# A change to a kernel

A Trainium2 kernel in raw Bass. Each change is traced through the code before it is run; then its result is given, and at the end why.

## The inputs

From the reference program:

~~~python
D_MODEL = 1024
BATCH = 1
SEQ = 512
DEPTH = 2
CHUNK = 64
D_FF = 2816
SSD_WIDTH = D_MODEL // 2
SSD_HEAD_DIM = 64
SSD_HEADS = SSD_WIDTH // SSD_HEAD_DIM
SSD_GROUPS = 2
SSD_STATE = 64
SSD_CONV = 4
SSD_CONV_DIM = SSD_WIDTH + 2 * SSD_GROUPS * SSD_STATE
HG_WIDTH = D_MODEL - SSD_WIDTH
HG_HEADS = 8
HG_VAL_HEAD = HG_WIDTH // HG_HEADS
HG_KEY_HEAD = 64
HG_KEY_DIM = HG_HEADS * HG_KEY_HEAD
HG_CHUNK = 16
D_MIX = SSD_WIDTH + HG_WIDTH
D_PROJ = SSD_WIDTH + SSD_CONV_DIM + SSD_HEADS + 2 * HG_KEY_DIM + 2 * HG_WIDTH
NORM_EPS = 1e-6
kernel_name = "hymba_ssd_hgrn2_macaron_trunk"
_drawn_inputs = setup_inputs
def setup_inputs(seed: int = 0) -> dict:
    key = jax.random.key(seed)
    ks = jax.random.split(key, 24)
    f32 = jnp.float32
    def nrm(k, shape, fan_in):
        return jax.random.normal(k, shape, f32) * (fan_in ** -0.5)
    def gain(k, shape):
        return 1.0 + 0.05 * jax.random.normal(k, shape, f32)
    u = jax.random.uniform(ks[11], (DEPTH, SSD_HEADS), f32)
    dt0 = jnp.exp(u * (jnp.log(0.1) - jnp.log(0.001)) + jnp.log(0.001))
    dt_bias = dt0 + jnp.log(-jnp.expm1(-dt0))
    return {
        "x": jax.random.normal(ks[0], (BATCH, SEQ, D_MODEL), f32),
        "ffn1_norm": gain(ks[1], (DEPTH, D_MODEL)),
        "ffn1_w_gate": nrm(ks[2], (DEPTH, D_MODEL, D_FF), D_MODEL),
        "ffn1_w_up": nrm(ks[3], (DEPTH, D_MODEL, D_FF), D_MODEL),
        "ffn1_w_down": nrm(ks[4], (DEPTH, D_FF, D_MODEL), D_FF),
        "mix_norm": gain(ks[5], (DEPTH, D_MODEL)),
        "w_in": nrm(ks[6], (DEPTH, D_MODEL, D_PROJ), D_MODEL),
        "ssd_conv_w": nrm(ks[7], (DEPTH, SSD_CONV, SSD_CONV_DIM), SSD_CONV),
        "ssd_conv_b": 0.02 * jax.random.normal(ks[8], (DEPTH, SSD_CONV_DIM), f32),
        "ssd_dt_bias": dt_bias,
        "ssd_a_log": jnp.log(jax.random.uniform(ks[9], (DEPTH, SSD_HEADS), f32, 1.0, 16.0)),
        "ssd_d": gain(ks[10], (DEPTH, SSD_HEADS)),
        "ssd_norm_w": gain(ks[12], (DEPTH, SSD_WIDTH)),
        "hg_lb_logits": 0.5 * jax.random.normal(ks[13], (DEPTH, HG_KEY_DIM), f32),
        "hg_norm_w": gain(ks[14], (DEPTH, HG_VAL_HEAD)),
        "w_out": nrm(ks[15], (DEPTH, D_MIX, D_MODEL), D_MIX),
        "ffn2_norm": gain(ks[16], (DEPTH, D_MODEL)),
        "ffn2_w_gate": nrm(ks[17], (DEPTH, D_MODEL, D_FF), D_MODEL),
        "ffn2_w_up": nrm(ks[18], (DEPTH, D_MODEL, D_FF), D_MODEL),
        "ffn2_w_down": nrm(ks[19], (DEPTH, D_FF, D_MODEL), D_FF),
        "final_norm": gain(ks[20], (D_MODEL,)),
    }
def setup_inputs(seed=0):
    import zlib
    import numpy as np
    out = dict(_drawn_inputs(seed))
    spreads = {}
    factors = {'ssd_conv_b': 2.851}
    for name, (base, spread) in spreads.items():
        noise = np.random.default_rng([zlib.crc32(name.encode()), seed]).standard_normal(out[name].shape)
        drawn = base * np.exp(spread * noise) if base else spread * noise
        out[name] = __import__('jax').numpy.asarray(drawn.astype(out[name].dtype))
    for name, factor in factors.items():
        out[name] = (out[name] * factor).astype(out[name].dtype)
    return out
~~~

## The kernel

This version passes the check below. Parts that the changes do not touch are left out, as marked.

~~~python
import numpy as np
import concourse.bass as bass
from concourse import mybir
from concourse.alu_op_type import AluOpType as ALU
from contextlib import ExitStack
F32 = mybir.dt.float32
F32R = mybir.dt.float32r
I32 = mybir.dt.int32
ACT = mybir.ActivationFunctionType
AX = mybir.AxisListType
P = 128
DEPTH = 2
T = 512
TC = T // P
D = 1024
KD = D // P
FF = 2816
NJ = FF // P
# ... lines 19 to 28 left out
NS = 4
BW = KD * P
UP_BLOCKS = 2 * NJ
DN_PIECES = [(0, 8), (8, 15), (15, 22)]
DN_BLOCKS = KD * len(DN_PIECES)
PROJ = ([("f", 0), ("f", 1), ("f", 2), ("f", 3), ("q", 0)]
# ... lines 35 to 37 left out
NPROJ = len(PROJ)
AT = {kp: n for n, kp in enumerate(PROJ)}
# ... lines 40 to 45 left out
for _n, (_kind, _) in enumerate(PROJ):
# ... lines 47 to 57 left out
W = FFN2 + UP_BLOCKS + DN_BLOCKS
assert W % NS == 0 and MIX0 % NS == 0 and FFN2 % NS == 0
LAST_BLOCK = {n: MIX0 + i for i, (n, _, _) in enumerate(PBLOCKS)}
VALUES0 = MIX0 + PBLOCKS.index((-1, 0, 2))
assert VALUES0 + VALUES - 1 == LAST_BLOCK[-1]
WN = 0
CW = WN + 3 * KD
CB = CW + 6 * 4
SN = CB + 6
DC = SN + NP
HN = DC + NP
DTB = HN + 1
ALOG = DTB + 1
NIN = ALOG + 1
LB = NIN
OLB = LB + NP
# ... lines 74 to 80 stand in the diff
         + [x for p in range(NP) for x in (("cv", p), ("z", p))] + [("g", 1), ("g", 2), ("g", 3)])
DVE_STEPS = 167
CONVS = ["B", "C", 0, 1, 2, 3]
class Event:
    def __init__(self, sem, per=0, before=0, credit=0):
        self.sem, self.per, self.first = sem, per, before + credit + 1
    def upto(self, l, k):
        return l * self.per + (k + self.first)
class Steps:
    def __init__(self, eng, sem):
        self.eng, self.sem, self.base, self.n = eng, sem, 0, 0
    def did(self, ins):
        ins.then_inc(self.sem, 1)
# ... lines 94 to 100 stand in the diff
            return at.enter_context(nc.sbuf_tensor(name, shape, dt))
        def ev(name, per=0, before=0, credit=0):
            return Event(ctx.enter_context(nc.semaphore(name)), per, before, credit)
        par = sb("par", [P, NCOL])
        par_all = sb("par_all", [P, DEPTH, NCOL])
        first = sb("first", [P, KD])
        lg = sb("lg", [P, DEPTH, NP])
        lt = sb("lt", [P, 3, NP])
        spare = sb("spare", [1, 1])
        rt = sb("rt", [P, TC])
# ... lines 111 to 121 left out
        hhi = sb("hhi", [P, KD, T], F32R)
# ... lines 123 to 127 left out
        raw = sb("raw", [P, NS, BW])
        whi = sb("whi", [P, NS, BW], F32R)
        wlo = sb("wlo", [P, NS, BW], F32R)
# ... lines 131 to 134 left out
        sq = sb("sq", [P, T])
        g2 = sb("g2", [P, 2, T])
        u2 = sb("u2", [P, 2, T])
        ident = sb("ident", [P, P])
# ... lines 139 to 141 left out
        def place(name, shape, kib, dt=F32, start=0):
            assert start + kib * 1024 + 4 * int(np.prod(shape[1:])) <= REGION, name
            return nc.alloc_sbuf_tensor_at(name, shape, dt, offset=base + start + int(kib * 1024))
        ahi = place("ahi", [P, NJ, T], 0, F32R)
        alo = place("alo", [P, NJ, T], 44, F32R)
        stage = place("stage", [P, TC, D], 0)
# ... lines 148 to 161 left out
        e1 = [put(f"e1_{i}", [P, T], kib) for i, kib in enumerate((12, 50))]
        e2 = [put(f"e2_{i}", [P, T], kib) for i, kib in enumerate((14, 52))]
        e4 = [put(f"e4_{i}", [P, T], kib) for i, kib in enumerate((16, 54))]
        t1 = put("t1", [P, T], 30)
        kdt = put("kdt", [P, TC, P], 20)
        w1 = [put(f"w1_{i}", [P, T], kib) for i, kib in enumerate((18, 56))]
# ... lines 168 to 171 left out
        e3 = [put(f"e3_{i}", [P, T], kib) for i, kib in enumerate((42, 60))]
        ks = put("ks", [P, T], 44)
        hs = put("hs", [P, TC - 1, HALF], 46)
        dch, to_q, to_k, f1, f2 = (put(name, [P, NP * TC, CT], 47 + 0.5 * i)
                                   for i, name in enumerate(("dch", "to_q", "to_k", "f1", "f2")))
# ... lines 177 to 190 left out
        olo = [put(f"olo{p}", [P, T], kib, F32R) for p, kib in enumerate((40, 2, 60, 58))]
        eh = u2
        ps = ctx.enter_context(nc.psum_tensor("ps", [P, 8, T], F32))
        def bank(i):
            return ps[:, i, :]
        def in_tiles(ap):
            return ap.rearrange("p (c t) -> p c t", c=TC)
        DOWN, NORM = 4, 6
# ... lines 199 to 216 stand in the diff
        x_sum = ev("x_sum", 3 * KD, KD)
        norm_sum = ev("norm_sum", 3)
        norm_rms = ev("norm_rms", 3)
        norm_spread = ev("norm_spread", 3)
        g_out = ev("g_out", 2 * NJ, credit=2)
        u_out = ev("u_out", 2 * NJ, credit=2)
        silu_g = ev("silu_g", 2 * NJ)
        hid = ev("hid", 2 * NJ)
        hid_high = ev("hid_high", 2 * NJ)
        hid_low = ev("hid_low", 2 * NJ)
        dve_step = ctx.enter_context(nc.semaphore("dve_step"))
        proj_out = ev("proj_out", NPROJ, credit=3)
        tanh = ev("tanh", len(TANHS))
        tanh_used = ev("tanh_used", len(TANHS), credit=2)
# ... lines 231 to 292 left out
        ssd_high = ev("ssd_high", NP)
        ssd_low = ev("ssd_low", NP)
        out_turned = ev("out_turned")
        out_act = ev("out_act")
        out_dve = ev("out_dve")
# ... lines 298 to 311 stand in the diff
                    sp.dma_start(dst, src).then_inc(full[q].sem, 16)
                def ffn(wb, up, dn, i0):
                    with sp.Fori(0, UP_BLOCKS // NS - i0) as i:
                        for q in range(NS):
                            load(wb + NS * i0 + NS * i + q, q, raw[:, q, :], up[l, NS * i + q])
                    for m in range(KD):
                        for s, (j0, j1) in enumerate(DN_PIECES):
                            w = wb + UP_BLOCKS + 3 * m + s
                            load(w, w % NS, raw[:, w % NS, 0:(j1 - j0) * P], dn[l, m, :, j0 * P:j1 * P])
                ffn(0, up1, dn1, 1)
                for i, (n, k0, k1) in enumerate(PBLOCKS):
                    w = MIX0 + i
                    if n == AT["dt", 0]:
                        load(w, w % NS, raw[:, w % NS, :].rearrange("p (k m) -> p k m", k=KD)[:, :, 0:8],
                             dtw[l])
                    elif n < 0:
                        load(w, w % NS, raw[:, w % NS, :], mix[l, mix_row(n, k0)])
                    else:
                        load(w, w % NS, raw[:, w % NS, 0:(k1 - k0) * P],
                             mix[l, mix_row(n), :, k0 * P:k1 * P])
                for m in range(KD):
                    w = OUT0 + m
                    load(w, w % NS, raw[:, w % NS, :], mix[l, MIX_ROWS + m])
# ... lines 335 to 347 stand in the diff
                ins.then_inc(consts.sem, 1)
                pool.wait_ge(consts.sem, n)
            made(pool.memset(ident[:], 0.0), 1)
            made(pool.affine_select(out=ident[:], in_=ident[:], compare_op=ALU.not_equal, fill=1.0, base=0,
                                    pattern=[[-1, P]], channel_multiplier=1), 2)
            made(pool.memset(ones[:], 1.0), 3)
            made(pool.memset(causal[:], 1.0), 4)
            made(pool.affine_select(out=causal[:], in_=causal[:], compare_op=ALU.is_ge, fill=0.0, base=0,
                                    pattern=[[1, P]], channel_multiplier=-1), 5)
            made(pool.memset(keep16[:], 1.0), 6)
            made(pool.memset(keep16[:, 0:T:CH], 0.0), 7)
# ... lines 359 to 388 stand in the diff
                    act.wait_ge(full[q].sem, 16 * ((w - q) // NS + l * (W // NS)) + 16)
                    act.wait_ge(blk.sem, blk.upto(l, w - NS))
                    act.activation(whi[:, q, :], raw[:, q, :], ACT.Copy).then_inc(high.sem, 1)
                def hi_i(wb, i, q):
                    act.wait_ge(full[q].sem, 16 * (wb // NS + 1) + 16 * i + l * (16 * W // NS))
                    act.wait_ge(blk.sem, blk.upto(l, wb + q - NS) + NS * i)
                    act.activation(whi[:, q, :], raw[:, q, :], ACT.Copy).then_inc(high.sem, 1)
                def ffn(c, wb, k0, gain0):
                    def hidden(i, first):
                        for jj in range(2):
                            k = NJ * c + jj
                            if first:
                                hi_i(wb + NS, i, 2 * jj)
                            act.wait_ge(g_out.sem, g_out.upto(l, k) + 2 * i)
                            act.activation(g2[:, jj, :], g2[:, jj, :], ACT.Silu).then_inc(silu_g.sem, 1)
                            if not first:
                                hi_i(wb + NS, i, 2 * jj)
                            act.wait_ge(hid.sem, hid.upto(l, k) + 2 * i)
                            act.activation(ahi[:, 2 * i + jj, :], u2[:, jj, :], ACT.Copy).then_inc(hid_high.sem, 1)
                            hi_i(wb + NS, i, 2 * jj + 1)
                    hidden(0, True)
                    with act.Fori(1, NJ // 2) as i:
                        hidden(i, False)
                    for m in range(KD):
                        w = wb + UP_BLOCKS + 3 * m
                        hi(w + NS)
                        hi(w + 1 + NS)
                        residual(l, k0 + m, par[:, gain0 + m:gain0 + m + 1])
                        hi(w + 2 + NS)
                act.wait_ge(par_set.sem, par_set.upto(l, 0))
                ffn(0, 0, 0, WN)
                def ready(e, k=0):
                    act.wait_ge(e.sem, e.upto(l, k))
                def do(e, out, in_, f, **kw):
                    act.activation(out, in_, f, **kw).then_inc(e.sem, 1)
                def do_tanh(kind, src):
                    i = TANHS.index(kind)
                    ready(tanh_used, i - 2)
                    do(tanh, th[:, i % 2, :], src, ACT.Tanh)
                def conv_src(t):
                    return {"B": bf[:], "C": cf[:]}[t] if isinstance(t, str) else xs[:, t % 2, :]
                def conv_start(t, n):
                    i = {"B": CONV_B, "C": CONV_C}.get(t, t)
                    ready(proj_out, n)
                    do(conv_first, conv_src(t), xr[:, 0:T], ACT.Identity,
                       scale=par[:, CW + 4 * i:CW + 4 * i + 1], bias=par[:, CB + i:CB + i + 1])
                def conv_tanh(t):
                    ready(conv, CONVS.index(t))
                    do_tanh(("cv", t), conv_src(t))
                def plain_tanh(kind, p):
                    ready(proj_out, AT[kind, p])
                    do_tanh((kind, p), g2[:, 0, :])
                def hg_exps(p):
                    ready(dist, 2 * p)
                    do(hexp, e2[p % 2][:], e1[p % 2][:], ACT.Exp, scale=-1.0)
# ... lines 444 to 447 left out
                def keys_copy(p):
                    ready(turned, p)
                    do(kd_tok, kdt[:, 0:TC - 1, :].rearrange("p c n -> p (c n)"), bank(3)[:, 0:T - P], ACT.Copy)
                def values_copy():
                    ready(blk, LAST_BLOCK[-1])
                    for c in range(TC):
                        do(v_tok, vt[:, c, :], bank(4 + c), ACT.Copy, scale=rt[:, c:c + 1])
                def hg_out(p):
                    ready(o_done, p)
                    do(o_out, km[:, p, :], bank(7), ACT.Square)
                    do(o_out, b[:, p, :], bank(7), ACT.Copy)
                def ssd_sq(p):
# ... lines 460 to 462 left out
                    do(y_sq, sqb[:] if p % 2 else sq[:], y2[:, p % 3, :], ACT.Square)
                def ssd_exps(p):
# ... lines 465 to 472 left out
                    for h in range(2):
                        k = 2 * p + h
                        for c in range(TC):
                            do(seg, lm[:, h, c * P:(c + 1) * P], in_tiles(bank(4 + h))[:, c, :], ACT.Relu,
                               scale=-1.0, bias=dts[:, 1, c, k:k + 1])
                    for h in range(2):
                        k = 2 * p + h
                        ready(seg, TC * k + TC - 1)
                        do(seg_exp, lm[:, h, :], lm[:, h, :], ACT.Exp, scale=-1.0)
                    if p:
                        ssd_sq(p - 1)
                def ssd_hi(p):
                    ready(ssd_y, p)
                    do(ssd_high, shi[:, p, :], y2[:, p % 3, :], ACT.Copy)
                def hg_hi(p):
                    ready(hg_y, p)
                    do(hg_high, ohi[:, p, :], b[:, p, :], ACT.Copy)
                def gate_log(p):
                    ready(f_gate, p)
                    do(f_log, b[:, p, :], b[:, p, :], ACT.Ln, scale=par[:, OLB + p:OLB + p + 1],
                       bias=par[:, LB + p:LB + p + 1])
                def keep_up(n):
                    for i, (nn, _, _) in enumerate(PBLOCKS):
                        if nn == n:
                            hi(MIX0 + i + NS)
                for n, (kind, pr) in enumerate(PROJ):
                    keep_up(n)
                    if kind == "f":
                        ready(proj_out, n)
                        do(f_exp, km[:, pr, :], g2[:, pr % 2, :], ACT.Exp, scale=-1.0)
                    if n == 2:
                        do(cleared, sm[:].rearrange("p a h t -> p (a h t)"),
                           keep16[:, 0:1].to_broadcast([P, 4 * T]), ACT.Copy)
# ... lines 506 to 521 left out
                    if kind == "q" and pr:
                        plain_tanh("q", pr)
                    if kind in ("B", "C"):
                        conv_start(kind, n)
# ... lines 526 to 530 left out
                    if n == AT["C", 0]:
# ... lines 532 to 534 left out
                        do(b_tok, bt[:].rearrange("p c n -> p (c n)"), bank(4), ACT.Copy)
                        conv_tanh("C")
                        hg_exps(3)
                    if kind == "dt":
# ... lines 539 to 549 left out
                    if kind == "xs":
                        conv_start(pr, n)
                        conv_tanh(pr)
                    if kind == "z":
# ... lines 554 to 559 left out
                    if kind == "g" and pr:
# ... lines 561 to 564 left out
                            ssd_sq(3)
                        hg_hi(pr)
                ssd_hi(2)
                ssd_hi(3)
                for m in range(KD):
                    hi(OUT0 + m + NS)
# ... lines 571 to 581 stand in the diff
            did, settle = own.did, own.settle
            tt, ts, stt = dve.tensor_tensor, dve.tensor_scalar, dve.scalar_tensor_tensor
            def rsqrt(e, rms, parts, src, scale):
                n, dst = src.shape[1], rms[:]
                ms, tmp = ntn[:, 0, 0:n], ntn[:, 1, 0:n]
                did(ts(ms, src, scale, EPS, ALU.mult, ALU.add))
# ... lines 588 to 602 left out
                settle()
                did(dve.tensor_copy(parts[:, 0, :], dst))
                settle()
                tt(parts[:, 1, :], dst, parts[:, 0, :].bitcast(F32), ALU.subtract).then_inc(e.sem, 1)
            def residual(l, k, gain, update):
# ... lines 608 to 617 stand in the diff
                else:
                    dve.wait_ge(x_sum.sem, x_sum.upto(l, k - 1))
                    tt(acc[:], acc[:], sq[:], ALU.add).then_inc(x_sum.sem, 1)
            def norm(l, ph):
                dve.wait_ge(norm_sum.sem, norm_sum.upto(l, ph))
                rsqrt(norm_rms, rt, rt2, bank(NORM)[:, 0:TC], 1.0 / D)
# ... lines 624 to 633 stand in the diff
                did(tt(lt[:, 0, :], lt[:, 0, :], lg[:, d, :], ALU.max))
            settle()
            tt(lg[:], lg[:], lt[:, 0:1, :].to_broadcast([P, DEPTH, NP]), ALU.subtract).then_inc(lg_max.sem, 1)
            did(ts(par_all[:, :, CW:SN], par_all[:, :, CW:SN], 0.5, None, ALU.mult))
            dve.wait_ge(lg_exp.sem, 2)
            did(ts(par_all[:, :, NEGA:NEGA + 1], par_all[:, :, NEGA:NEGA + 1], -1.0, None, ALU.mult))
            did(dve.tensor_copy(lt[:, 0, :], lg[:, 0, :]))
            for d in range(1, DEPTH):
                settle()
                did(tt(lt[:, 0, :], lt[:, 0, :], lg[:, d, :], ALU.add))
# ... lines 644 to 646 left out
            did(tt(lg[:], lg[:], lt[:, 1:2, :].to_broadcast([P, DEPTH, NP]), ALU.mult))
            settle()
            did(dve.tensor_copy(lt[:, 2, :], lg[:, 0, :]))
            for d in range(DEPTH):
                settle()
                if d:
                    did(tt(lt[:, 2, :], lt[:, 2, :], lg[:, d, :], ALU.add))
                    settle()
                did(tt(par_all[:, d, LB:LB + NP], lt[:, 2, :], lg[:, 0, :], ALU.subtract))
# ... lines 656 to 669 stand in the diff
            ahead = own.n
            with dve.Fori(0, DEPTH) as l:
                own.base, own.n = l * DVE_STEPS + ahead, 0
                dve.wait_ge(dve_step, own.base)
                dve.wait_ge(x_low.sem, x_low.upto(l, -1))
                dve.tensor_copy(par[:], par_all[:, l, :]).then_inc(par_set.sem, 1)
                dve.wait_ge(par_set.sem, par_set.upto(l, 0))
                def ready(e, k=0):
                    dve.wait_ge(e.sem, e.upto(l, k))
# ... lines 679 to 685 left out
                def ffn(c, wb, k0, gain0):
# ... lines 687 to 689 left out
                    with dve.Fori(0, NJ // 2) as i:
                        for jj in range(2):
                            k = NJ * c + jj
                            dve.wait_ge(blk.sem, blk.upto(l, wb + 2 * jj) + NS * i)
                            made(g_out, tt(g2[:, jj, :], bank(jj), r[:], ALU.mult))
                            dve.wait_ge(blk.sem, blk.upto(l, wb + 2 * jj + 1) + NS * i)
                            made(u_out, tt(u2[:, jj, :], bank(2 + jj), r[:], ALU.mult))
                            dve.wait_ge(u_out.sem, u_out.upto(l, k) + 2 * i)
                            dve.wait_ge(silu_g.sem, silu_g.upto(l, k) + 2 * i)
                            made(hid, tt(u2[:, jj, :], g2[:, jj, :], u2[:, jj, :], ALU.mult))
                            dve.wait_ge(hid_high.sem, hid_high.upto(l, k) + 2 * i)
                            made(hid_low, tt(alo[:, 2 * i + jj, :], u2[:, jj, :],
                                             ahi[:, 2 * i + jj, :].bitcast(F32), ALU.subtract))
                    for m in range(KD):
                        def down(m):
                            ready(blk, wb + UP_BLOCKS + 3 * m + 2)
                            return stt(x[:, m, :], bank(DOWN + m % 2), 0.5, x[:, m, :], ALU.mult, ALU.add)
                        residual(l, k0 + m, col(gain0 + m), down)
                ffn(0, 0, 0, WN)
                norm(l, 1)
                def evac(n):
                    kind, p = PROJ[n]
                    ready(blk, LAST_BLOCK[n])
                    src = bank(n % 3)
                    if kind == "f":
                        made(proj_out, tt(g2[:, p % 2, :], src, r[:], ALU.mult))
                    elif kind == "dt":
                        made(proj_out, tt(dtb[:], src[0:8, :], r[0:8, :], ALU.mult))
                    elif kind in ("B", "C", "xs"):
                        made(proj_out, tt(xr[:, 3:T + 3], src, r[:], ALU.mult))
                    else:
                        before = [t for t in TANHS[:TANHS.index((kind, p))] if t[0] != "cv"]
                        if before:
                            ready(tanh_used, TANHS.index(before[-1]))
                        made(proj_out, stt(g2[:, 0, :], src, 0.5, r[:], ALU.mult, ALU.mult))
                def silu(kind, half, dst, e=None):
                    i = TANHS.index(kind)
                    ready(tanh, i)
                    made(tanh_used, stt(dst, th[:, i % 2, :], 1.0, half, ALU.add, ALU.mult))
# ... lines 729 to 740 left out
                def dt_first():
                    ready(proj_out, AT["dt", 0])
# ... lines 743 to 758 left out
                def convolve(t):
                    dst = {"B": bf[:], "C": cf[:]}[t] if isinstance(t, str) else xs[:, t % 2, :]
                    i = {"B": CONV_B, "C": CONV_C}.get(t, t)
                    ready(conv_first, CONVS.index(t))
# ... lines 763 to 770 left out
                    ready(conv, CONVS.index(t))
                def conv_out(t):
                    dst = {"B": bf[:], "C": cf[:]}[t] if isinstance(t, str) else xs[:, t % 2, :]
                    silu(("cv", t), dst, dst)
                def hg_dist(p):
# ... lines 776 to 779 left out
                    made(dist, tt(e1[p % 2][:].rearrange("p (c i) -> p c i", i=CH), bb,
                                  bb[:, :, CREF:CREF + 1].to_broadcast([P, T // CH, CH]), ALU.subtract))
                    made(dist, tt(e4[p % 2][:].rearrange("p (c i) -> p c i", i=CH),
                                  bb[:, :, CH - 1:CH].to_broadcast([P, T // CH, CH]), bb, ALU.subtract))
# ... lines 784 to 941 left out
                for n, (kind, pr) in enumerate(PROJ):
                    if n != AT["q", 0]:
                        evac(n)
                    if kind == "f":
# ... lines 946 to 965 left out
                    if n in (AT["q", 1], AT["q", 2], AT["q", 3]):
# ... lines 967 to 973 left out
                        if pr == 3:
# ... lines 975 to 978 left out
                            made(acb_split, tt(acbs[32:40, :], acb[:], acbs[0:8, :].bitcast(F32), ALU.subtract))
                    if kind in ("B", "C"):
                        hg_dist(2 if kind == "B" else 3)
                        convolve(kind)
                        conv_out(kind)
                        hg_k(2 if kind == "B" else 3)
                    if kind == "dt":
                        dt_first()
                    if n == AT["g", 0]:
                        ready(proj_out, n)
# ... lines 989 to 991 left out
                    if kind == "xs":
# ... lines 993 to 1010 left out
                    if kind == "z":
                        ready(proj_out, n)
# ... lines 1013 to 1018 left out
                    if n == AT["g", 1]:
                        ssd_states(3)
                        ready(proj_out, n)
# ... lines 1022 to 1028 left out
                    if n == AT["g", 2]:
                        ready(proj_out, n)
# ... lines 1031 to 1044 left out
                for m in range(KD):
                    def mixed(m):
                        ready(blk, OUT0 + m)
                        return stt(x[:, m, :], bank(MIXED[m % 4]), 1.0, x[:, m, :], ALU.mult, ALU.add)
                    residual(l, KD + m, col(WN + KD + m), mixed)
                ffn(1, FFN2, 2 * KD, WN + 2 * KD)
                assert own.n == DVE_STEPS, own.n
            own.base, own.n = ahead + DEPTH * DVE_STEPS, 0
# ... lines 1053 to 1075 stand in the diff
                mm(dst, whi[:, q, s], mh, start=start, stop=False)
                mm(dst, whi[:, q, s], ml, start=False, stop=False)
                return mm(dst, wlo[:, q, s], mh, start=False, stop=stop)
            def norm_products(l, ph):
                pe.wait_ge(x_sum.sem, x_sum.upto(l, KD * ph - 1))
                for c in range(TC):
# ... lines 1082 to 1084 left out
            def spread(e, dst, parts):
                for c in range(TC):
                    for part in range(2):
                        last = mm(dst[:, c * P:(c + 1) * P], parts[:, part, c:c + 1].to_broadcast([P, P]), identr[:],
                                  start=part == 0, stop=part == 1)
                last.then_inc(e.sem, 1)
            def norm_spreads(l, ph):
                pe.wait_ge(norm_rms.sem, norm_rms.upto(l, ph))
                spread(norm_spread, bank(NORM), rt2)
            def h_tile(k):
                return hhi[:, k, :], hlo[:, k, :]
            with pe.Fori(0, DEPTH) as l:
                def ready(e, k=0):
                    pe.wait_ge(e.sem, e.upto(l, k))
# ... lines 1099 to 1103 left out
                    if (n, k) == (1, 3):
                        norm_spreads(l, ph)
                def ffn(c, wb):
                    ph = 2 * c
                    def begin(i, q):
                        jj, kind = q // 2, q % 2
# ... lines 1110 to 1115 stand in the diff
                        for step in range(KD + NS - 1):
# ... lines 1117 to 1123 stand in the diff
                                    last = tile_products(q, k)
                                if k == KD - 1:
                                    last.then_inc(blk.sem, 1)
                            if step == KD - 2:
                                norm_products(l, ph)
                            if step == KD:
                                norm_spreads(l, ph)
                    def up(i, peeled):
                        for q in range(NS):
                            begin(i, q)
# ... lines 1134 to 1142 left out
                    with pe.Fori(1, NJ // 2) as i:
                        up(i, False)
                    with pe.Fori(0, 2) as i:
                        for mm4 in range(4):
                            pe.wait_ge(x_tile.sem, x_tile.upto(l, KD * ph + mm4 - 2) + 4 * i)
                            for s, (j0, j1) in enumerate(DN_PIECES):
                                w = wb + UP_BLOCKS + 3 * mm4 + s
                                ready(hid_low, NJ * c + j1 - 1)
                                pe.wait_ge(split.sem, split.upto(l, w) + 12 * i)
                                for j in range(j0, j1):
                                    last = products(bank(DOWN + mm4 % 2), w % NS, j - j0,
                                                    (ahi[:, j, :], alo[:, j, :]), j == 0, j == NJ - 1)
                                last.then_inc(blk.sem, 1)
                ffn(0, 0)
                def cols_of(c):
                    return slice(c * P, (c + 1) * P)
                def values(i, w):
                    q = w % NS
                    for c in range(TC):
                        for kk in range(2):
                            k = 2 * i + kk
                            rows = slice(kk * T, kk * T + T)
                            mm(bank(4 + c), hhi[:, k, cols_of(c)], whi[:, q, rows], start=k == 0, stop=False)
                            mm(bank(4 + c), hlo[:, k, cols_of(c)], whi[:, q, rows], start=False, stop=False)
                            last = mm(bank(4 + c), hhi[:, k, cols_of(c)], wlo[:, q, rows],
                                      start=False, stop=k == KD - 1)
                    last.then_inc(blk.sem, 1)
                def dt_turn():
                    for a, src in enumerate((dtb, acb)):
                        for c in range(TC):
                            last = pe.transpose(bank(4)[:, a * 32 + c * 8:a * 32 + c * 8 + 8],
                                                src[:, cols_of(c)], ident[0:8, 0:8])
                    last.then_inc(dt_turned.sem, 1)
                def chunk_ends():
                    ready(dt_tok)
                    mm(bank(4)[:, 2 * TC * 8:3 * TC * 8], ident[:, P - 1:P].to_broadcast([P, P]),
                       dts[:, 1].rearrange("p c h -> p (c h)"), start=True, stop=True).then_inc(last_sums.sem, 1)
                def b_turn():
                    ready(tanh_used, TANHS.index(("cv", "B")))
                    for c in range(TC):
                        last = pe.transpose(bank(4)[:, cols_of(c)], bf[:, cols_of(c)], ident[:])
                    last.then_inc(b_turned.sem, 1)
                def cb_products():
                    ready(tanh_used, TANHS.index(("cv", "C")))
                    ready(score_masked, 5)
                    for c in range(TC):
                        for g in range(2):
                            gg = slice(HALF * g, HALF * g + HALF)
# ... lines 1191 to 1194 left out
                def hg_turn(p):
# ... lines 1196 to 1198 left out
                    for c in range(TC - 1):
                        last = pe.transpose(bank(3)[:, cols_of(c)], ks[:, cols_of(c)], ident[:])
# ... lines 1201 to 1209 left out
                def hg_tile_scores(p, c):
                    def scores(h, s0, t0, n, keys, queries):
                        c0 = c * P
                        hh = slice(HALF * h, HALF * h + HALF)
# ... lines 1214 to 1345 left out
                for i, (n, k0, k1) in enumerate(PBLOCKS):
# ... lines 1347 to 1368 left out
                    if n in SCORES:
                        hg_scores(SCORES.index(n))
                        hg_contribs(SCORES.index(n))
                    if n in OUTS:
                        hg_outs(OUTS.index(n))
                    if n in TURNS:
                        hg_turn(TURNS.index(n))
# ... lines 1376 to 1414 left out
                for m in range(4):
                    ready(split, OUT0 + m)
                    if m >= 2:
                        ready(proj_out, NPROJ - 2)
# ... lines 1419 to 1425 left out
                for m in range(4, KD):
                    ready(split, OUT0 + m)
                    ready(x_tile, KD + m - 4)
# ... lines 1429 to 1431 left out
            for i, (half, c) in enumerate(OUT_PIECES):
                if i in (0, TC):
                    pe.wait_ge(x_low.sem, x_low.upto(DEPTH, half * KD // 2 - KD // 2 - 1))
                if i == TC:
                    norm_products(DEPTH, 0)
                if OUT_BANKS[i] == NORM:
                    pe.wait_ge(norm_rms.sem, norm_rms.upto(DEPTH, 0))
                for j in range(KD // 2):
                    m = half * (KD // 2) + j
                    dst = bank(OUT_BANKS[i])[:, j * P:(j + 1) * P]
                    mm(dst, hhi[:, m, c * P:(c + 1) * P], identr[:], start=True, stop=False)
                    last = mm(dst, hlo[:, m, c * P:(c + 1) * P], identr[:], start=False, stop=True)
                last.then_inc(out_turned.sem, 1)
def kernel(**inputs):
    import concourse.bacc as bacc
    from concourse.bass_utils import run_bass_kernel_spmd
    a = {k: np.asarray(v) for k, v in inputs.items()}
    def tile_cols(v):
        return np.moveaxis(v.reshape(*v.shape[:-1], -1, P), -1, -2)
    def k_major(w, j0, n):
        w = w[:, :, j0:j0 + n]
        return w.reshape(w.shape[0], -1, P, n).transpose(0, 2, 1, 3)
    def col_tiles(w):
        d, k, n = w.shape
        return w.reshape(d, k // P, P, n // P, P).transpose(0, 3, 2, 1, 4).reshape(d, n // P, P, k)
    def up(gate, up_):
        t = np.stack([col_tiles(gate), col_tiles(up_)], axis=2)
        return np.ascontiguousarray(t.reshape(DEPTH, UP_BLOCKS, P, BW))
    def rows8(v):
        out = np.zeros((DEPTH, P, 1), np.float32)
        out[:, :8, 0] = v
        return out
    following = np.concatenate([a["ffn1_norm"][1:], a["final_norm"][None]])
    cols = np.concatenate([
        tile_cols(a["mix_norm"]), tile_cols(a["ffn2_norm"]), tile_cols(following),
        a["ssd_conv_w"].reshape(DEPTH, 4, 6, P).transpose(0, 3, 2, 1).reshape(DEPTH, P, 24),
        tile_cols(a["ssd_conv_b"]), tile_cols(a["ssd_norm_w"]),
        tile_cols(np.repeat(a["ssd_d"], HALF, axis=1)),
        np.tile(a["hg_norm_w"], (1, 2))[:, :, None],
# ... lines 1471 to 1475 left out
                        ("i", 512), ("g", 512)):
        starts[name], at = at, at + width
    blocks = [k_major(w_in, starts[kind] + P * p, P).reshape(DEPTH, P, BW) for kind, p in PROJ if kind != "dt"]
    values = k_major(w_in, starts["i"], 4 * P)
    blocks[VALUES_AFTER + 1:VALUES_AFTER + 1] = [values[:, :, 2 * i:2 * i + 2].reshape(DEPTH, P, BW) for i in range(VALUES)]
# ... lines 1481 to 1487 stand in the diff
        "mix": np.ascontiguousarray(mix), "dtw": np.ascontiguousarray(k_major(w_in, starts["dt"], 8)),
        "up2": up(a["ffn2_w_gate"], a["ffn2_w_up"]), "dn2": np.ascontiguousarray(col_tiles(a["ffn2_w_down"])),
    }
    nc = bacc.Bacc("TRN2", target_bir_lowering=False, num_devices=1)
    aps = [nc.dram_tensor(f"in_{k}", v.shape, mybir.dt.from_np(v.dtype), kind="ExternalInput").ap()
           for k, v in arrays.items()]
    out = nc.dram_tensor("out_0", a["x"].shape, F32, kind="ExternalOutput").ap()
    trunk_kernel(nc, *aps, out)
    r = run_bass_kernel_spmd(nc, [{f"in_{k}": v for k, v in arrays.items()}], core_ids=[0])
    return r.results[0]["out_0"]
~~~

## The check

Each version is built for the chip and then run in the instruction-level simulator with its race detector on. The run must end, and the outputs must be finite and agree with the reference within bounds. A version can fail by a data race, a semaphore race, a deadlock, NaN or inf, wrong values, a read of memory that it has not written, or a refusal by the build. The simulator fills memory that was never written with NaN and refuses most reads of bytes that still belong to an earlier tile.

## Change 1, to the kernel above

~~~diff
--- before.py
+++ after.py
@@ -74,7 +74,7 @@
 NEGA = OLB + NP
 NCOL = NEGA + 1
 CONV_B, CONV_C = 4, 5
-LEADS = (0, 1, 3, 4)
+LW = BW // 2
 OUT_PIECES = [(half, c) for half in range(2) for c in range(TC)]
 OUT_BANKS = (0, 1, 2, 3, 4, 5, 7, 6)
 TANHS = ([("q", 0), ("q", 1), ("cv", "B"), ("q", 2), ("cv", "C"), ("q", 3), ("g", 0)]
@@ -94,7 +94,7 @@
         self.n += 1
     def settle(self):
         self.eng.wait_ge(self.sem, self.base + self.n)
-def trunk_kernel(nc, x_in, cols, first_norm, logits, lead, up1, dn1, mix, dtw, up2, dn2, out):
+def trunk_kernel(nc, x_cols, cols, first_norm, logits, lead, up1, dn1, mix, dtw, up2, dn2, out):
     ctx = ExitStack()
     with ctx:
         def sb(name, shape, dt=F32, at=ctx):
@@ -199,18 +199,21 @@
         MIXED = (4, 5, 0, 2)
         GROUP0 = (TC - 1) * P
         loaded = ev("loaded")
-        x_part = [ev(f"x_part{i}") for i in range(4)]
+        gain_in = ev("gain_in")
+        x_in = [ev(f"x_in{m}") for m in range(KD)]
+        lead_in = [ev(f"lead_in{q}") for q in range(NS)]
+        lead_high = ev("lead_high")
+        lead_split = ev("lead_split")
         stored = ev("stored")
         consts = ev("consts")
         full = [ev(f"raw_full{s}") for s in range(NS)]
         high = ev("high", W)
-        split = ev("split", W)
+        split = ev("split", W, credit=1)
         blk = ev("blk", W)
         par_set = ev("par_set", 1)
         lg_max = ev("lg_max")
         lg_exp = ev("lg_exp")
-        x_turned = ev("x_turned")
-        x_tile = ev("x_tile", 3 * KD, KD, 2)
+        x_tile = ev("x_tile", 3 * KD, credit=2)
         x_high = ev("x_high", 3 * KD, KD)
         x_low = ev("x_low", 3 * KD, KD)
         x_sq = ev("x_sq", 3 * KD, KD)
@@ -298,14 +301,11 @@
         block = ctx.enter_context(nc.Block())
         @block.sync
         def _(sp):
-            sp.dma_start(par_all[:, :, 0:NIN], cols).then_inc(loaded.sem, 16)
-            sp.dma_start(first[:], first_norm).then_inc(loaded.sem, 16)
-            sp.dma_start(lg[:], logits).then_inc(loaded.sem, 16)
-            for i in range(4):
-                part = slice(i * D // 4, (i + 1) * D // 4)
-                sp.dma_start(stage[:, :, part], x_in.rearrange("b (c p) d -> p (b c) d", p=P)[:, :, part])\
-                    .then_inc(x_part[i].sem, 16)
-                sp.dma_start(raw[:, i, :], lead[0, i]).then_inc(full[i].sem, 16)
+            for m in range(KD):
+                sp.dma_start(x[:, m, :], x_cols[m]).then_inc(x_in[m].sem, 16)
+                q, part = m % NS, slice(m // NS * LW, m // NS * LW + LW)
+                sp.dma_start(raw[:, q, part], lead[0, q, :, part])\
+                    .then_inc((full if m >= NS else lead_in)[q].sem, 16)
             with sp.Fori(0, DEPTH) as l:
                 def load(w, q, dst, src):
                     sp.wait_ge(split.sem, split.upto(l, w - NS))
@@ -335,13 +335,12 @@
                 ffn(FFN2, up2, dn2, 0)
                 for q in range(NS):
                     load(W + q, q, raw[:, q, :], lead[l + 1, q])
-            for i, (half, c) in enumerate(OUT_PIECES):
-                made = out_dve if i % 2 else out_act
-                sp.wait_ge(made.sem, i // 2 + 1)
-                piece = slice(half * T, half * T + T)
-                sp.dma_start(out.rearrange("b (c p) d -> p (b c) d", p=P)[:, c, piece], stage[:, c, piece])\
+            for c in range(TC):
+                sp.wait_ge(out_act.sem, c + 1)
+                sp.wait_ge(out_dve.sem, c + 1)
+                sp.dma_start(out.rearrange("b (c p) d -> p (b c) d", p=P)[:, c, :], stage[:, c, :])\
                     .then_inc(stored.sem, 16)
-            sp.wait_ge(stored.sem, 16 * len(OUT_PIECES))
+            sp.wait_ge(stored.sem, 16 * TC)
         @block.gpsimd
         def _(pool):
             def made(ins, n):
@@ -359,30 +358,52 @@
             made(pool.memset(headsum[:], 0.0), 8)
             made(pool.memset(headsum[0:HALF, 0:31:10], 1.0), 9)
             made(pool.memset(headsum[HALF:P, 1:32:10], 1.0), 10)
-            with pool.Fori(0, DEPTH * W // NS + 1) as i:
+            for q in range(NS):
+                pool.wait_ge(lead_high.sem, q + 1)
+                pool.tensor_tensor(wlo[:, q, 0:LW], raw[:, q, 0:LW], whi[:, q, 0:LW].bitcast(F32),
+                                   ALU.subtract).then_inc(lead_split.sem, 1)
+            for q in range(NS):
+                pool.wait_ge(high.sem, q + 1)
+                pool.tensor_tensor(wlo[:, q, LW:BW], raw[:, q, LW:BW], whi[:, q, LW:BW].bitcast(F32),
+                                   ALU.subtract).then_inc(split.sem, 1)
+            with pool.Fori(1, DEPTH * W // NS + 1) as i:
                 for q in range(NS):
                     pool.wait_ge(high.sem, NS * i + (q + 1))
                     pool.tensor_tensor(wlo[:, q, :], raw[:, q, :], whi[:, q, :].bitcast(F32),
                                        ALU.subtract).then_inc(split.sem, 1)
         @block.scalar
         def _(act):
+            act.dma_start(first[:], first_norm).then_inc(gain_in.sem, 16)
+            act.dma_start(par_all[:, :, 0:NIN], cols).then_inc(loaded.sem, 16)
+            act.dma_start(lg[:], logits).then_inc(loaded.sem, 16)
+            def squares(l, k):
+                if not (isinstance(l, int) and l == 0 and k == -KD):
+                    act.wait_ge(x_sum.sem, x_sum.upto(l, k - 1))
+                act.activation(sq[:], x[:, k % KD, :], ACT.Square).then_inc(x_sq.sem, 1)
+            def residual(l, k, gain):
+                m = k % KD
+                act.wait_ge(x_tile.sem, x_tile.upto(l, k))
+                act.activation(hhi[:, m, :], x[:, m, :], ACT.Copy, scale=gain).then_inc(x_high.sem, 1)
+                squares(l, k)
+            act.wait_ge(gain_in.sem, 16)
+            for m in range(KD):
+                q = m % NS
+                if m >= NS:
+                    squares(0, m - NS - KD)
+                act.wait_ge(x_in[m].sem, 16)
+                act.activation(hhi[:, m, :], x[:, m, :], ACT.Copy, scale=first[:, m:m + 1]).then_inc(x_high.sem, 1)
+                if m < NS:
+                    act.wait_ge(lead_in[q].sem, 16)
+                    act.activation(whi[:, q, 0:LW], raw[:, q, 0:LW], ACT.Copy).then_inc(lead_high.sem, 1)
+                else:
+                    act.wait_ge(full[q].sem, 16)
+                    act.activation(whi[:, q, LW:BW], raw[:, q, LW:BW], ACT.Copy).then_inc(high.sem, 1)
+            for m in range(NS, KD):
+                squares(0, m - KD)
             act.wait_ge(lg_max.sem, 1)
             act.activation(lg[:], lg[:], ACT.Exp).then_inc(lg_exp.sem, 1)
             act.activation(par_all[:, :, NEGA:NEGA + 1], par_all[:, :, ALOG:ALOG + 1], ACT.Exp)\
                .then_inc(lg_exp.sem, 1)
-            def residual(l, k, gain):
-                m = k % KD
-                act.wait_ge(x_tile.sem, x_tile.upto(l, k))
-                act.activation(hhi[:, m, :], x[:, m, :], ACT.Copy, scale=gain).then_inc(x_high.sem, 1)
-                if not (isinstance(l, int) and l == 0 and k == -KD):
-                    act.wait_ge(x_sum.sem, x_sum.upto(l, k - 1))
-                act.activation(sq[:], x[:, m, :], ACT.Square).then_inc(x_sq.sem, 1)
-            for m in range(KD):
-                residual(0, m - KD, first[:, m:m + 1])
-                if m in LEADS:
-                    q = LEADS.index(m)
-                    act.wait_ge(full[q].sem, 16)
-                    act.activation(whi[:, q, :], raw[:, q, :], ACT.Copy).then_inc(high.sem, 1)
             with act.Fori(0, DEPTH) as l:
                 def hi(w, q=None):
                     q = w % NS if q is None else q
@@ -571,11 +592,10 @@
                     residual(l, KD + m, par[:, WN + KD + m:WN + KD + m + 1])
                 ffn(1, FFN2, 2 * KD, WN + 2 * KD)
             act.wait_ge(norm_rms.sem, norm_rms.upto(DEPTH, 0))
-            for i, (half, c) in enumerate(OUT_PIECES):
-                if i % 2 == 0:
-                    act.wait_ge(out_turned.sem, i + 1)
-                    act.activation(stage[:, c, half * T:half * T + T], bank(OUT_BANKS[i]), ACT.Copy,
-                                   scale=rt[:, c:c + 1]).then_inc(out_act.sem, 1)
+            for c in range(TC):
+                act.wait_ge(out_turned.sem, c + 1)
+                act.activation(stage[:, c, 0:T], bank(OUT_BANKS[c]), ACT.Copy,
+                               scale=rt[:, c:c + 1]).then_inc(out_act.sem, 1)
         @block.vector
         def _(dve):
             own = Steps(dve, dve_step)
@@ -608,10 +628,15 @@
                 update(k % KD).then_inc(x_tile.sem, 1)
                 low_and_sum(l, k, gain)
             def low_and_sum(l, k, gain):
+                low_part(l, k, gain)
+                sum_of_squares(l, k)
+            def low_part(l, k, gain):
                 m = k % KD
                 dve.wait_ge(x_high.sem, x_high.upto(l, k))
                 stt(hlo[:, m, :], x[:, m, :], gain, hhi[:, m, :].bitcast(F32), ALU.mult, ALU.subtract)\
                     .then_inc(x_low.sem, 1)
+            def sum_of_squares(l, k):
+                m = k % KD
                 dve.wait_ge(x_sq.sem, x_sq.upto(l, k))
                 if m == 0:
                     dve.tensor_copy(acc[:], sq[:]).then_inc(x_sum.sem, 1)
@@ -624,10 +649,16 @@
             def norm_copy(l, ph):
                 dve.wait_ge(norm_spread.sem, norm_spread.upto(l, ph))
                 did(dve.tensor_copy(r[:], bank(NORM)))
-            for e, n in ((g_out, 2), (u_out, 2), (proj_out, 3), (x_tile, 2), (tanh_used, 2)):
+            for e, n in ((g_out, 2), (u_out, 2), (proj_out, 3), (x_tile, 2), (tanh_used, 2), (split, 1)):
                 for _ in range(n):
                     dve.sem_inc(e.sem, 1)
-            dve.wait_ge(loaded.sem, 48)
+            for m in range(KD):
+                if m >= NS:
+                    sum_of_squares(0, m - NS - KD)
+                low_part(0, m - KD, first[:, m:m + 1])
+            for m in range(NS, KD):
+                sum_of_squares(0, m - KD)
+            dve.wait_ge(loaded.sem, 32)
             did(dve.tensor_copy(lt[:, 0, :], lg[:, 0, :]))
             for d in range(1, DEPTH):
                 settle()
@@ -656,14 +687,6 @@
             settle()
             did(ts(par_all[:, :, OLB:OLB + NP], par_all[:, :, LB:LB + NP], -1.0, 1.0, ALU.mult, ALU.add))
             dve.wait_ge(consts.sem, 10)
-            def turned_in(m):
-                dve.wait_ge(x_turned.sem, m + 1)
-                dve.tensor_copy(x[:, m, :], bank(DOWN + m % 4)).then_inc(x_tile.sem, 1)
-            turned_in(0)
-            for m in range(KD):
-                if m + 1 < KD:
-                    turned_in(m + 1)
-                low_and_sum(0, m - KD, first[:, m:m + 1])
             did(dve.tensor_copy(identr[:], ident[:]))
             did(tt(pick2[:], ident[0:40, 0:8], ident[0:40, 32:40], ALU.add))
             did(ts(acbs[:], keep16[0:40, :], 0.0, None, ALU.mult))
@@ -1053,23 +1076,14 @@
             dve.wait_ge(norm_sum.sem, norm_sum.upto(DEPTH, 0))
             rsqrt(norm_rms, rt, None, bank(NORM)[:, 0:TC], 1.0 / D)
             dve.wait_ge(norm_rms.sem, norm_rms.upto(DEPTH, 0))
-            for i, (half, c) in enumerate(OUT_PIECES):
-                if i % 2:
-                    dve.wait_ge(out_turned.sem, i + 1)
-                    dve.tensor_scalar(stage[:, c, half * T:half * T + T], bank(OUT_BANKS[i]), rt[:, c:c + 1], None,
-                                      ALU.mult).then_inc(out_dve.sem, 1)
+            for c in range(TC):
+                dve.wait_ge(out_turned.sem, TC + c + 1)
+                dve.tensor_scalar(stage[:, c, T:2 * T], bank(OUT_BANKS[TC + c]), rt[:, c:c + 1], None,
+                                  ALU.mult).then_inc(out_dve.sem, 1)
         @block.tensor
         def _(pe):
             mm = pe.matmul
             pe.wait_ge(consts.sem, 10)
-            for m in range(KD):
-                pe.wait_ge(x_part[m // 2].sem, 16)
-                if m >= 4:
-                    pe.wait_ge(x_tile.sem, x_tile.upto(0, m - KD - 4))
-                for c in range(TC):
-                    last = pe.transpose(bank(DOWN + m % 4)[:, c * P:(c + 1) * P], stage[:, c, m * P:(m + 1) * P],
-                                        ident[:])
-                last.then_inc(x_turned.sem, 1)
             def products(dst, q, piece, moving, start, stop):
                 s = slice(piece * P, piece * P + P)
                 mh, ml = moving
@@ -1110,6 +1124,12 @@
                         free = (g_out, u_out)[kind]
                         pe.wait_ge(free.sem, free.upto(l, NJ * c + jj - 2) + 2 * i)
                         pe.wait_ge(split.sem, split.upto(l, wb + q) + NS * i)
+                    def begin_lead(q):
+                        jj, kind = q // 2, q % 2
+                        free = (g_out, u_out)[kind]
+                        pe.wait_ge(free.sem, free.upto(l, NJ * c + jj - 2))
+                        pe.wait_ge(lead_split.sem, q + 1)
+                        pe.wait_ge(split.sem, l * (W + q + 1) + 1)
                     def tile_products(q, k):
                         return products(bank(2 * (q % 2) + q // 2), q, k, h_tile(k), k == 0, k == KD - 1)
                     def up_staggered():
@@ -1117,7 +1137,9 @@
                             for q in range(NS):
                                 k = step - q
                                 if k == 0:
-                                    begin(0, q)
+                                    begin_lead(q)
+                                if k == KD // 2:
+                                    ready(split, wb + q)
                                 if q == 0 and k < KD:
                                     ready(x_low, KD * ph - KD + k)
                                 if 0 <= k < KD:
@@ -1481,7 +1503,7 @@
     up1 = up(a["ffn1_w_gate"], a["ffn1_w_up"])
     mix = np.concatenate([np.stack(blocks, axis=1), col_tiles(a["w_out"])], axis=1)
     arrays = {
-        "x": a["x"], "cols": np.ascontiguousarray(cols.transpose(1, 0, 2)),
+        "x": np.ascontiguousarray(a["x"][0].T.reshape(KD, P, T)), "cols": np.ascontiguousarray(cols.transpose(1, 0, 2)),
         "first_norm": np.ascontiguousarray(tile_cols(a["ffn1_norm"][0])),
         "logits": np.ascontiguousarray(tile_cols(a["hg_lb_logits"]).transpose(1, 0, 2)),
         "lead": np.concatenate([up1[:, :NS], up1[-1:, :NS]]), "up1": np.ascontiguousarray(up1[:, NS:]), "dn1": np.ascontiguousarray(col_tiles(a["ffn1_w_down"])),
~~~

### Trace

1. The diff, in order.
- `LEADS` goes; `LW = BW // 2` = 512 is added. The first argument is now `x_cols`.
- Semaphores: `x_part` and `x_turned` go. `gain_in`, eight `x_in`, four `lead_in`, `lead_high` and `lead_split` come. `split` gets `credit=1`; `x_tile` loses `before=KD`.
- SP: eight x tiles go straight into `x[:, m, :]`, eight half lead blocks into `raw`. The store becomes four DMAs of whole rows.
- Pool: four low-half splits, four high-half splits, and the loop starts at 1.
- ACT: issues the `first`, `cols` and `logits` DMAs; `squares` is separated from `residual`; half-block copies; output pieces 0..3.
- DVE: `low_part` and `sum_of_squares` are separated; a credit on `split`; start-up sums move before the logits; output pieces 4..7.
- PE: transposes go; `begin_lead` and `ready(split, wb + q)` at k=4 come.
- Host: x is passed transposed.

2. x layout. `a["x"][0].T` is (1024, 512), reshaped to (8, 128, 512); tile m holds features 128m to 128m+127 on partitions and tokens along the row. The removed transposes produced the same. The output DRAM tensor still uses `a["x"].shape`. Values agree.

3. `x_tile` numbering. Now `first` = 0+2+1 = 3. The first real residual, l=0 k=0, waits for 3: two credits plus one update. The PE down wait with mm4=0, i=0 has k=-2, value 1, met by a credit. For l=1, k=0: 27 = 2+24+1. The eight start-up increments went together with `before=KD`, so the count is consistent.

4. Who writes `x`, `first` and `raw` before the reads? ACT waits `gain_in` 16, then `x_in[m]` 16, writes `hhi[:, m, :]` and raises `x_high`. DVE's `low_part(0, m - KD, ...)` waits `x_high.upto(0, m-8)` = m+1, so it inherits both DMA completions. `first` has no direct DVE wait, yet the chain `gain_in`, ACT, `x_high` covers it. The logits and columns are two DMAs on `loaded`, waited at 32, the full sum. ACT reads `ALOG` only after `lg_max`, which DVE raises after its own wait on `loaded`. ACT DMAs are HWDGE according to the Trainium skill's DMA page, so the issuer is legal.

5. Start-up squares, traced for a cycle. ACT at m=4 runs `squares(0, -8)` without a wait, giving `x_sq` = 1. DVE at m=4 waits 1, copies to `acc`, `x_sum` = 1. ACT at m=5 waits `x_sum.upto(0, -8)` = 1. It continues k=-7..-5, then -4..-1, ending at 8 on both. DVE's `low_part` at m=4 waits for `x_high` 5, which ACT issues after square -8 and needs nothing from DVE. ACT m=5 needs sum -8, which precedes DVE's `low_part` m=4. No cycle. `sq` is rewritten only after its sum, so no overwrite either.

6. Half lead blocks. DMA m<4 writes `raw[:, q, 0:512]` on `lead_in[q]`; m>=4 writes 512:1024 on `full[q]`. ACT waits the matching one. Pool's low split waits `lead_high` q+1, its high split `high` q+1. PE pieces k=0..3 lie in columns 0..511 and k=4..7 in 512..1023, where `k == KD // 2` adds a wait for `split.upto(0, q)` = q+2. The reload of slot 0, w=4, waits for `split` 2. Is the low half free then? Pool's low splits come before its high ones, and the copy by ACT also precedes, so the overwrite is ordered provided 2 means credit plus first split.

7. Does 2 always mean that? Call DVE's credit C and Pool's high-half increments S1, S2. S2 needs `high` 2, which ACT raises at m=5 after waiting `x_sum` 1. DVE raises `x_sum` after its credit loop. So S2 follows C, and a count of 2 is exactly C with S1. The reload and the later waits are sound; l=1 gives W+q+2 in both `begin_lead` and `upto`.

8. What about value 1? `pe.wait_ge(split.sem, l*(W + q + 1) + 1)` for l=0 asks for 1. Who can make it 1? C comes from `dve.sem_inc(e.sem, 1)`. S1 comes from Pool's `ALU.subtract).then_inc(split.sem, 1)` at q=0. S1 needs `high` 1, from ACT at m=4. ACT up to that point waited `gain_in`, `x_in[0..4]`, `lead_in[0..3]` and `full[0]`; `squares(0, -8)` skips the `x_sum` wait. Nothing there comes from DVE, so C and S1 are unordered.

9. Does something on PE order C before that wait? At step 0, q=0, `begin_lead(0)` runs before `ready(x_low, ...)`. Its earlier waits are `consts` 10 from Pool, `g_out.upto(0, -2)` = 1 and `lead_split` 1. The `g_out` credit comes from DVE, but ahead of `split` in the tuple, so it does not imply C. Hence the wait for 1 can be met by DVE's credit or by Pool's first high-half increment. For begin_lead(1) PE has already passed `x_low` 1, which follows C.

10. How do the other credited events differ? `g_out`, `u_out`, `proj_out`, `x_tile` and `tanh_used` are all raised by DVE, in the same queue as their credits, so each value has one source. `split` alone has two raising engines. The data read after the wait at q=0 is guarded by `lead_split`, so values would remain right; the ambiguity is in the semaphore itself.

11. Output. ACT takes pieces 0..3 (banks 0..3) with `out_turned` 1..4, DVE takes 4..7 (banks 4, 5, 7, 6) with 5..8. SP waits both at c+1 before storing row c; `stored` 64 is the sum of four DMAs. Both readers of `rt` follow `norm_rms`. PE waits for `norm_rms` before reusing bank 6. Closed.

12. `identr` is written by DVE after the sums, and the first `norm_spreads` waits `norm_rms`, raised later on DVE. The constants are covered by `consts` 10 on PE. Closed.

13. Weighing: data, values and progress hold. The one fault is the first `begin_lead(0)` wait on `split` at 1, which two unordered increments from DVE and Pool can each meet. It is present on every run, as a missing order and not as a wrong number, and comes near the start. The forecast is a semaphore race report; the residual doubt is whether the detector counts an early credit that in practice always lands first.

Verdict before the run: it fails with a semaphore race (chance of passing: 23 in 100).

### Result

The version failed with a semaphore race.

~~~text
SemaphoreRace: Pool (I-918) increments semaphore 123:split from 1 to 2 and is not ordered after PE (I-7496)'s wait for it >= 1, which can be met by DVE (I-2346) (incremented it to 1) and also by this update: on hardware the wait may pass after either.
~~~

## Trying a fix

Steps 8 and 9 found it: DVE (I-2346) is the `split` credit, Pool (I-918) the first high-half split, PE (I-7496) the wait in `begin_lead(0)`. A repair can order Pool's increment after the credit; one Pool wait does so and keeps the half-block scheme.

~~~diff
--- before.py
+++ after.py
@@ -363,4 +363,5 @@
                 pool.tensor_tensor(wlo[:, q, 0:LW], raw[:, q, 0:LW], whi[:, q, 0:LW].bitcast(F32),
                                    ALU.subtract).then_inc(lead_split.sem, 1)
+            pool.wait_ge(split.sem, 1)
             for q in range(NS):
                 pool.wait_ge(high.sem, q + 1)
~~~

Every Pool increment of `split` now follows a wait that only DVE's credit can meet, so PE's wait for 1 counts the credit and all later increments are ordered after it. No count changes. DVE raises its credits before any wait, so Pool cannot deadlock there. The residual risk is a second fault behind the first, for example in left-out callers of `begin_lead`, whose split value ignores `wb`. Chance of passing: 85 in 100.

The patched version passed the check.

The run confirms that one Pool wait clears the report and that the run still ends; the patched version was not run on a chip. The patch cures the fault: value 1 is now always the credit. It gives up only the freedom of Pool's high-half splits to start before the credit. By the printed waits the data were already guarded, so the patch makes a real order but changes no value. One correction to the forecast: `begin_lead(q)` is called in the printed `up_staggered`; the left-out callers, at which it guessed, can only be those of `up_staggered`.

## Why change 1 failed

The rule: an increment that a wait did not count is safe when it is ordered after the wait, or after the increments that the wait counted. Pool's first high-half increment was neither. Before change 1 `split` had no credit and, in the printed lines, only Pool raised it, so its values came in one order.

By the code a chip would not be harmed (not run). The low half is guarded by `lead_split`. The high half of slot 0 and the slot 0 reload wait for 2, which needs both increments, since Pool's second increment follows `x_sum` 1 and so the credit.

The trace in hindsight. The forecast before the first run was right. Steps 8 and 9 decided it, and they hold: neither Pool's path to its first increment nor PE's earlier waits include the DVE credit. Step 7 correctly kept the waits for 2 out of it. The result settles the doubt of step 13: the checker reports the pair although DVE's credit landed first in the run. The patched version passed with that one order added, which fits step 13's view that this was the one fault.

To carry over. When a credit is added to a semaphore, check that the engine paying it is the one that makes the later increments, or that each of these is ordered after the credit or after the wait that counts the credit. Test the wait for the credit's own value, even if the data is guarded by another semaphore.
